# A change to a kernel

A Trainium2 kernel in Tile. Each change is traced through the code before it is run; then its result is given, and at the end why.

## The inputs

From the reference program:

~~~python
D_MODEL = 1024
BATCH = 1
SEQ = 2048
DEPTH = 1
D_PLE = 256
GRID_W = 64
D_NA = D_MODEL // 2
NA_HEADS = 8
NA_HEAD_DIM = D_NA // NA_HEADS
NA_WIN_H = 8
NA_WIN_W = 16
NA_QBLOCK_W = 16
NA_KBLOCK_W = 32
NA_BIAS_H = 2 * NA_WIN_H - 1
NA_BIAS_W = 2 * NA_WIN_W - 1
D_ML = D_MODEL - D_NA
ML_HEADS = 4
ML_HEAD_DIM = D_ML // ML_HEADS
ML_CONV = 5
ML_CHUNK = 128
N_GATES = 4 * ML_HEADS
D_IN = 3 * D_NA + 4 * D_ML + N_GATES
D_MIX = D_NA + D_ML
N_GROUPS = 4
EXPERTS_PER_GROUP = 8
N_EXPERTS = N_GROUPS * EXPERTS_PER_GROUP
TOP_K = 2
D_EXPERT = 512
MOE_BLOCK = 128
EPS = 1e-6
NEG_INF = -1e30
kernel_name = 'hybrid_na2d_mlstm_hmoe_encoder'
_drawn_inputs = setup_inputs
def setup_inputs(seed: int = 0) -> dict:
    key = jax.random.key(seed)
    ks = jax.random.split(key, 26)
    f32 = jnp.float32
    def nrm(k, shape, scale):
        return jax.random.normal(k, shape, f32) * scale
    def gain(k, shape):
        return 1.0 + nrm(k, shape, 0.02)
    f_bias = jnp.linspace(3.0, 6.0, ML_HEADS, dtype=f32)
    b_gate = jnp.concatenate([
        nrm(ks[2], (DEPTH, ML_HEADS), 0.1),
        f_bias + nrm(ks[3], (DEPTH, ML_HEADS), 0.1),
        nrm(ks[4], (DEPTH, ML_HEADS), 0.1),
        f_bias + nrm(ks[5], (DEPTH, ML_HEADS), 0.1)], axis=-1)
    return {
        'x': nrm(ks[0], (BATCH, SEQ, D_MODEL), 1.0),
        'p': nrm(ks[1], (DEPTH, BATCH, SEQ, D_PLE), 1.0),
        'w_in': nrm(ks[6], (DEPTH, D_MODEL, D_IN), D_MODEL ** -0.5),
        'b_gate': b_gate,
        'conv_w': nrm(ks[7], (DEPTH, ML_CONV, 2 * D_ML), ML_CONV ** -0.5),
        'conv_b': nrm(ks[8], (DEPTH, 2 * D_ML), 0.02),
        'rpb': nrm(ks[9], (DEPTH, NA_HEADS, NA_BIAS_H, NA_BIAS_W), 0.1),
        'g_na': gain(ks[10], (DEPTH, D_NA)),
        'g_ml': gain(ks[11], (DEPTH, D_ML)),
        'w_out': nrm(ks[12], (DEPTH, D_MIX, D_MODEL), D_MIX ** -0.5),
        'g_mix': gain(ks[13], (DEPTH, D_MODEL)),
        'g_moe': gain(ks[14], (DEPTH, D_MODEL)),
        'w_route_group': nrm(ks[15], (DEPTH, D_MODEL, N_GROUPS), D_MODEL ** -0.5),
        'b_route_group': nrm(ks[16], (DEPTH, N_GROUPS), 0.01),
        'w_route_expert': nrm(ks[17], (DEPTH, D_MODEL, N_EXPERTS), D_MODEL ** -0.5),
        'b_route_expert': nrm(ks[18], (DEPTH, N_EXPERTS), 0.01),
        'w_exp_gate': nrm(ks[19], (DEPTH, N_EXPERTS, D_MODEL, D_EXPERT), D_MODEL ** -0.5),
        'w_exp_up': nrm(ks[20], (DEPTH, N_EXPERTS, D_MODEL, D_EXPERT), D_MODEL ** -0.5),
        'w_exp_down': nrm(ks[21], (DEPTH, N_EXPERTS, D_EXPERT, D_MODEL), D_EXPERT ** -0.5),
        'g_ple': gain(ks[22], (DEPTH, D_MODEL)),
        'w_ple': nrm(ks[23], (DEPTH, D_PLE, D_MODEL), D_PLE ** -0.5),
        'w_ple_gate': nrm(ks[24], (DEPTH, D_MODEL, D_MODEL), D_MODEL ** -0.5),
        'g_final': gain(ks[25], (D_MODEL,)),
    }
def setup_inputs(seed=0):
    import zlib
    import numpy as np
    out = dict(_drawn_inputs(seed))
    spreads = {}
    factors = {'conv_b': 5.146,
     'g_na': 8.677,
     'g_ml': 16.028,
     'b_route_group': 29.642,
     'b_route_expert': 15.853,
     'g_ple': 64.0,
     'g_final': 7.855,
     'g_moe': 4.965}
    for name, (base, spread) in spreads.items():
        noise = np.random.default_rng([zlib.crc32(name.encode()), seed]).standard_normal(out[name].shape)
        drawn = base * np.exp(spread * noise) if base else spread * noise
        out[name] = jnp.asarray(drawn.astype(out[name].dtype))
    for name, factor in factors.items():
        out[name] = (out[name] * factor).astype(out[name].dtype)
    return out
~~~

## The kernel

This version passes the check below. Parts that the changes do not touch are left out, as marked.

~~~python
import math
from contextlib import ExitStack
import concourse.bass as bass
import concourse.tile as tile
from concourse import mybir
from concourse._compat import with_exitstack
F32 = mybir.dt.float32
R32 = mybir.dt.float32r
BF16 = mybir.dt.bfloat16
I32 = mybir.dt.int32
AF = mybir.ActivationFunctionType
OP = mybir.AluOpType
AX = mybir.AxisListType
PSUM = bass.MemoryType.PSUM
DRAM = bass.MemoryType.DRAM
S = 2048
D = 1024
EPS = 1e-6
NEG = -1e30
CONV = 5
def bcast_rows(ap, n, parts=128, off=0):
    return bass.AP(tensor=ap.tensor, offset=ap.offset + off, ap=[[0, parts], [1, n]])
@with_exitstack
def kernel_body(
    ctx: ExitStack, tc: tile.TileContext,
    x, p, w_in, b_gate, conv_w, conv_b, rpb, g_na, g_ml, w_out, g_mix, g_moe,
    w_route_group, b_route_group, w_route_expert, b_route_expert,
    w_exp_gate, w_exp_up, w_exp_down, g_ple, w_ple, w_ple_gate, g_final,
    na_hot, na_bad, out, stop=99,
):
# ... lines 31 to 33 left out
    w_in = w_in[0]
    dpool = ctx.enter_context(tc.tile_pool(name="scratch", bufs=1, space=DRAM))
    cpool = ctx.enter_context(tc.tile_pool(name="consts", bufs=1))
    q_s = dpool.tile([8, 128, S], F32, name="q_s")
    kh_s = dpool.tile([8, 64, S], F32, name="kh_s")
    kl_s = dpool.tile([8, 64, S], F32, name="kl_s")
    v_s = dpool.tile([S, 512], F32, name="v_s")
    qk_s = dpool.tile([1024, S], F32, name="qk_s")
    vm_s = dpool.tile([S, 512], F32, name="vm_s")
    so_s = dpool.tile([S, 512], F32, name="so_s")
# ... lines 44 to 47 left out
    y_s = dpool.tile([2 * S + NT * 128, D], F32, name="y_s")
    ji = cpool.tile([128, 128], I32, name="ji")
    nc.gpsimd.iota(ji, pattern=[[1, 128]], base=0, channel_multiplier=-1)
    ident = cpool.tile([128, 128], F32, name="ident")
    nc.vector.tensor_scalar(ident, ji, 0.0, None, op0=OP.is_equal)
# ... lines 53 to 56 left out
    def tok(c):
        return slice(c * 128, c * 128 + 128)
    def rsqrt(pool, ss, n, w):
# ... lines 60 to 67 left out
        for _ in range(3):
# ... lines 69 to 76 left out
    def rms_scale(pool, src, n, sq):
        ss = pool.tile([128, 1], F32, name="ss")
        nc.scalar.activation(sq, src, AF.Square, accum_out=ss)
        return rsqrt(pool, ss, n, 1)
    def split(hi, lo, src, sc=1.0):
        nc.scalar.activation(hi, src, AF.Copy, scale=sc)
        if sc == 1.0:
            nc.vector.tensor_tensor(lo, src, hi.bitcast(F32), op=OP.subtract)
        else:
            nc.vector.scalar_tensor_tensor(lo, src, sc, hi.bitcast(F32), op0=OP.mult, op1=OP.subtract)
    def sb(stack, name, bufs, side=None):
        return stack.enter_context(tc.tile_pool(name=name, bufs=bufs, side=side, reuse_waits="tile"))
    def psb(stack, name, bufs):
        return stack.enter_context(tc.tile_pool(name=name, bufs=bufs, space=PSUM, reuse_waits="tile"))
    RW = 1088
    rp_s = dpool.tile([8, 128, RW], F32, name="rp_s")
    yn_s = dpool.tile([S, 512], F32, name="yn_s")
    nm_s = dpool.tile([128, 128], F32, name="nm_s")
    wi_s = dpool.tile([128, 128], F32, name="wi_s")
    kn_s = dpool.tile([S, 512], F32, name="kn_s")
    cb_s = dpool.tile([16, 128, 516], F32, name="cb_s")
    h_s = dpool.tile([S, D], F32, name="h_s")
    t_s = dpool.tile([S, D], F32, name="t_s")
# ... lines 100 to 106 stand in the diff
    dcb = cpool.tile([128, 8, 16], F32, name="dcb")
    logit = cpool.tile([128, 16, 36], F32, name="logit")
    rev = cpool.tile([128, 128], F32, name="rev")
    ones = cpool.tile([128, 128], F32, name="ones")
    def gate_prep(gp, gps):
        j2 = gp.tile([128, 128], I32, name="j2", tag="g_b")
        nc.gpsimd.iota(j2, pattern=[[1, 128]], base=-127, channel_multiplier=1)
        nc.vector.tensor_scalar(rev, j2, 0.0, None, op0=OP.is_equal)
        nc.vector.memset(ones, 1.0)
        def T(nm, tag=None):
            return gp.tile([128, 128], F32, name=nm, tag=tag or nm)
        def P(shape):
            return gps.tile(shape, F32, name="gps", tag="mm")
        def local(src, nm):
            ps = P([128, 128])
            v = src.rearrange("p d h c -> p (d h c)")
            nc.tensor.matmul(ps[0:64], v[:, 0:64], ident, start=True, stop=True)
            nc.tensor.matmul(ps[64:128], v[:, 64:128], rev, start=True, stop=True)
            t = T(nm)
            nc.vector.tensor_copy(t, ps)
            return t
# ... lines 128 to 131 left out
        nc.scalar.activation(e, e, AF.Exp, scale=-1.0)
        z = T("g_z")
        nc.vector.tensor_scalar(z, e, 2.0, None, op0=OP.add)
        nc.vector.reciprocal(z, z)
# ... lines 136 to 151 left out
        pr = P([1, 2, 128])
        nc.tensor.matmul(pr[:, 0, :], cm, ident, start=True, stop=True)
        nc.tensor.matmul(pr[:, 1, :], b[:, 127:128], ident, start=True, stop=True)
        row = gp.tile([1, 2, 8, 16], F32, name="g_row")
        nc.vector.tensor_copy(row.rearrange("p a b c -> p a (b c)"), pr)
# ... lines 157 to 171 left out
        nc.scalar.activation(wi, nm, AF.Exp, bias=mc)
        ws = T("g_ws", "g_p")
        nc.scalar.activation(ws, u, AF.Exp, bias=nm[:, 127:128])
        gd = T("g_gd", "li")
        nc.vector.tensor_tensor(gd, b, M, op=OP.add)
        nc.scalar.activation(gd, gd, AF.Exp, scale=-1.0)
        dg = T("g_dg", "lf")
        nc.vector.tensor_scalar(dg, ident, wi[:, 127:128], None, op0=OP.mult)
        ps = P([128, 128])
        nc.tensor.matmul(ps, ones, dg, start=True, stop=True)
        nc.vector.tensor_copy(dcb.rearrange("p g c -> p (g c)"), ps)
        def turned(src):
            ps = P([128, 128])
            nc.tensor.transpose(ps, src, ident)
            t = gp.tile([128, 128], F32, name="g_t", bufs=2)
            nc.vector.tensor_copy(t, ps)
            return t
        for src, dst in ((u, u_c), (ws, ws_c), (gd, gd_c)):
            t = turned(src)
            ps = P([128, 64])
            nc.tensor.matmul(ps, rev, t[:, 64:128], start=True, stop=True)
            dv = dst.rearrange("p g c -> p (g c)")
            nc.vector.tensor_copy(dv[:, 0:64], t[:, 0:64])
            nc.vector.tensor_copy(dv[:, 64:128], ps)
        for src, dst in ((nm, nm_s), (wi, wi_s)):
            t = turned(src)
            ps = P([128, 128])
            nc.tensor.matmul(ps[64:128], t[:, 64:128], rev, start=True, stop=True)
            nc.vector.tensor_copy(src[64:128], ps[64:128])
            nc.sync.dma_start(dst, src)
    def na_phase(wk, psc):
        v_r = v_s.rearrange("(r c) d -> r c d", c=64)
# ... lines 204 to 284 stand in the diff
                                        axis=AX.X, op=OP.add)
            r = rsqrt(wk, ss.rearrange("p a b -> p (a b)"), 64, 16)
            rv = r.rearrange("p (a o) -> p a o", o=1).to_broadcast([128, 16, 64])
            ov = o_all.rearrange("p a (b d) -> p (a b) d", d=64)
            nc.vector.tensor_tensor(ov, ov, rv, op=OP.mult)
            g_ = gna[:, hg * 256:hg * 256 + 256].rearrange("p (o d) -> p o d", o=1).to_broadcast([128, 4, 256])
            nc.gpsimd.tensor_tensor(o_all, o_all, g_, op=OP.mult)
# ... lines 292 to 315 stand in the diff
        aT = {}
        def norm_block(xpool, ptp, b):
            hi = apool.tile([128, 8, 512], R32, name="a_hi", tag="a_hi")
            lo = apool.tile([128, 8, 512], R32, name="a_lo", tag="a_lo")
            aT[b] = (hi, lo)
            for t in range(4):
                r0 = b * 512 + t * 128
                xt = xpool.tile([128, D], F32, name="xt")
                nc.sync.dma_start(xt, x[r0:r0 + 128, :])
                xn = xpool.tile([128, D], F32, name="xn")
                r = rms_scale(xpool, xt, D, xn)
                nc.vector.scalar_tensor_tensor(xn, xt, r, gm, op0=OP.mult, op1=OP.mult)
                for k0 in (0, 4):
                    tp = ptp.tile([128, 4, 128], F32, name="tp")
                    for k in range(4):
                        nc.tensor.transpose(tp[:, k, :], xn[:, (k0 + k) * 128:(k0 + k + 1) * 128], ident)
                    split(hi[:, k0:k0 + 4, t * 128:(t + 1) * 128], lo[:, k0:k0 + 4, t * 128:(t + 1) * 128], tp)
        def col_group(W, ct, b):
            hi, lo = aT[b]
# ... lines 335 to 344 stand in the diff
            hi, lo = aT[b]
            ps = pmm.tile([128, 512], F32, name="mm")
# ... lines 347 to 355 stand in the diff
            for ct in range(2):
                h0 = u * 4 + ct * 2
                ps = col_group(W, ct, b)
                eh = pool.tile([128, 512], R32, name="eh")
                el = pool.tile([128, 512], R32, name="el")
                if is_k:
                    split(eh, el, ps)
                else:
                    perm = "p (c i j) -> p i c j"
                    split(eh.rearrange(perm, c=4, i=8), el.rearrange(perm, c=4, i=8),
                          ps.rearrange("p (i c j) -> p i c j", c=4, i=8))
                tk = slice(b * 512, b * 512 + 512)
                for j in range(2):
                    pr = slice(j * 64, j * 64 + 64)
                    dh, dl = (kh_s[h0 + j], kl_s[h0 + j]) if is_k else (q_s[h0 + j, 0:64], q_s[h0 + j, 64:128])
                    nc.scalar.dma_start(dh[:, tk], eh.bitcast(F32)[pr])
                    nc.gpsimd.dma_start(dl[:, tk], el.bitcast(F32)[pr])
        def do_v(W, u, b):
            for t in range(4):
                ps = row_group(W, 256, b, t)
                ev = epool.tile([128, 512], F32, name="ev")
                nc.scalar.activation(ev[:, :256], ps[:, :256], AF.Copy)
                r0 = b * 512 + t * 128
                nc.scalar.dma_start(v_s[r0:r0 + 128, u * 256:u * 256 + 256], ev[:, :256])
        def do_vog(W, u, b):
            c0 = u * 260
            for t in range(4):
                ps = row_group(W, 260, b, t)
                ev = epool.tile([128, 512], F32, name="ev")
                tt = b * 4 + t
                nv = max(0, min(512 - c0, 260))
                no = max(0, min(1024 - c0, 260)) - nv
                if nv:
                    nc.scalar.activation(ev[:, :nv], ps[:, :nv], AF.Copy)
                    nc.scalar.dma_start(vm_s[tok(tt), c0:c0 + nv], ev[:, :nv])
                if no:
                    oc = c0 + nv - 512
# ... lines 393 to 401 left out
        def do_mqk(W, u, b):
            for ct in range(2):
                c = u * 2 + ct
                z = epool.tile([128, 520], F32, name="z")
                o0 = 2 if b == 0 else 4
                if b == 0:
                    nc.vector.memset(z[:, 0:2], 0.0)
                else:
                    nc.vector.tensor_copy(z[:, 0:4], tail[:, c, :])
                if b == 3:
                    nc.vector.memset(z[:, 516:518], 0.0)
                ps = col_group(W, ct, b)
                nc.scalar.activation(z[:, o0:o0 + 512], ps, AF.Copy)
                if b < 3:
                    nc.vector.tensor_copy(tail[:, c, :], z[:, o0 + 508:o0 + 512])
                n = (510, 512, 512, 514)[b]
                t0 = 0 if b == 0 else b * 512 - 2
                acc = epool.tile([128, 520], F32, name="acc")
                nc.scalar.activation(acc[:, :n], z[:, 0:n], AF.Identity, bias=cb_[:, c:c + 1], scale=cw[:, 0, c:c + 1])
                for j in range(1, CONV):
                    nc.vector.scalar_tensor_tensor(acc[:, :n], z[:, j:j + n], cw[:, j, c:c + 1], acc[:, :n],
                                                   op0=OP.mult, op1=OP.add)
                nc.scalar.activation(z[:, :n], acc[:, :n], AF.Sigmoid)
                sc = 128.0 ** -0.5 if c < 4 else 1.0
# ... lines 426 to 431 stand in the diff
            nc.sync.dma_start(gm, bcast_rows(g_mix, D))
            def unit(kind, u):
                if kind == "q":
                    return load_w(u * 256, 256, 0.125), lambda W, b: do_qk(W, u, b, xpool, False)
                if kind == "k":
                    return load_w(512 + u * 256, 256), lambda W, b: do_qk(W, u, b, xpool, True)
                if kind == "v":
                    return load_w(1024 + u * 256, 256), lambda W, b: do_v(W, u, b)
                if kind == "g":
                    return load_w(2560 + u * 260, 260), lambda W, b: do_vog(W, u, b)
                return load_w(1536 + u * 256, 256), lambda W, b: do_mqk(W, u, b)
            def run(units, blocks):
                us = [unit(*u) for u in units]
                for b in blocks:
                    for W, f in us:
                        f(W, b)
            norm_block(xpool, ptp, 0)
            Wq = unit("q", 0)
            norm_block(xpool, ptp, 1)
            nc.sync.dma_start(gml, bcast_rows(g_ml, 512))
            for j in range(CONV):
                nc.sync.dma_start(cw[:, j, :], conv_w[0, j].rearrange("(c p) -> p c", p=128))
            nc.sync.dma_start(cb_, conv_b[0].rearrange("(c p) -> p c", p=128))
            rt = xpool.tile([8, 26, 32], F32, name="xt")
            nc.vector.memset(rt, 0.0)
            nc.sync.dma_start(rt[:, 5:20, 0:31], rpb[0])
            for i in range(8):
                nc.sync.dma_start(bass.AP(tensor=rp_s.tensor, offset=rp_s.offset + i * (16 * RW + 32),
                                          ap=[[128 * RW, 8], [RW + 1, 16], [1, 832]]),
                                  rt.rearrange("h (o a) b -> h o (a b)", o=1).to_broadcast([8, 16, 832]))
            for b in (0, 1):
                Wq[1](Wq[0], b)
            for u in (("q", 1), ("k", 0), ("k", 1), ("v", 0), ("v", 1), ("g", 0), ("g", 1), ("g", 2), ("g", 3),
                      ("m", 0), ("m", 1)):
                run([u], (0, 1))
            run([("m", 2), ("m", 3)], (0, 1))
            norm_block(xpool, ptp, 2)
            norm_block(xpool, ptp, 3)
            run([("q", 0), ("q", 1)], (2, 3))
# ... lines 471 to 487 stand in the diff
    for k in range(8):
        raw = wopool.tile([128, D], F32, name="wo_raw", bufs=1)
        nc.sync.dma_start(raw, w_out[0, k * 128:(k + 1) * 128, :])
        hi = wopool.tile([128, D], R32, name="wo_hi", bufs=8)
        lo = wopool.tile([128, D], R32, name="wo_lo", bufs=8)
        split(hi, lo, raw)
        his.append(hi)
        los.append(lo)
    if stop <= 2:
        return
    with ExitStack() as ph:
        lc = sb(ph, "l_c", 1)
        lw = sb(ph, "l_w", 2)
        pqk = psb(ph, "l_qk", 1)
        pnd = psb(ph, "l_nd", 2)
        pst = psb(ph, "l_st", 1)
        pmm = psb(ph, "l_mm", 3)
        ptp = psb(ph, "l_tp", 1)
        mk = []
        for d, op in ((0, OP.is_lt), (1, OP.is_gt)):
            m = lc.tile([128, 1, 128], F32, name=f"mk{d}")
            nc.vector.tensor_scalar(m[:, 0, :], ji, 0.0, NEG, op0=op, op1=OP.mult)
            mk.append(m.to_broadcast([128, 4, 128]))
# ... lines 511 to 521 left out
        def new_state(d, cc, C, kn, v1):
            vw = lw.tile([128, 4, 129], F32, name="vw")
            wv = ws_c[:, d * 4:d * 4 + 4, cc:cc + 1]
            nc.gpsimd.tensor_tensor(vw, v1, wv.to_broadcast([128, 4, 129]), op=OP.mult)
# ... lines 526 to 541 left out
        for c in range(15, -1, -1):
# ... lines 543 to 546 left out
            for h in range(4):
                nc.tensor.transpose(ps[:, h, :], kT[:, h, :], ident)
            kn = lw.tile([128, 4, 128], F32, name="kn")
            nc.scalar.activation(kn, ps, AF.Copy)
# ... lines 551 to 554 left out
        def attend(c, C):
# ... lines 556 to 568 left out
            for d in range(2):
                cc = c if d == 0 else 15 - c
                bc = lw.tile([128, 4, 128], F32, name="bc")
                nc.sync.dma_start(bc, bass.AP(tensor=nm_s.tensor, offset=nm_s.offset + (d * 64 + cc) * 128,
                                              ap=[[0, 128], [2048, 4], [1, 128]]))
                qw = lw.tile([128, 4, 128], F32, name="qw")
                nc.sync.dma_start(qw, bass.AP(tensor=wi_s.tensor, offset=wi_s.offset + (d * 64 + cc) * 128,
# ... lines 576 to 579 left out
                for h in range(4):
                    nc.scalar.activation(E[:, h, :], bc[:, h, :], AF.Exp, bias=u_c[:, d * 4 + h, cc:cc + 1])
# ... lines 582 to 585 left out
                for hp_ in range(2):
# ... lines 587 to 591 left out
                    nds.append(nd)
# ... lines 593 to 596 left out
                    nc.vector.reciprocal(dv, dv)
                    for j in range(2):
                        h = hp_ * 2 + j
                        src = nd[:, j, 0:128]
                        if d == 0:
                            nc.scalar.activation(hf[:, h, :], src, AF.Copy, scale=dn[:, h:h + 1])
# ... lines 603 to 608 left out
        def mixed(c, hf):
# ... lines 610 to 614 left out
            sq = lw.tile([128, 128], F32, name="sq_m", bufs=1)
            for h in range(4):
                nc.scalar.activation(sq, hf[:, h, :], AF.Square, accum_out=ss[:, h:h + 1])
# ... lines 618 to 621 left out
            yh = lw.tile([128, 8, 128], R32, name="yh")
            yl = lw.tile([128, 8, 128], R32, name="yl")
            for k0 in (0, 4):
                ty = pmm.tile([128, 4, 128], F32, name="mm")
                for j in range(4):
                    src = yn[:, j * 128:j * 128 + 128] if k0 == 0 else hf[:, j, :]
                    nc.tensor.transpose(ty[:, j, :], src, ident)
                split(yh[:, k0:k0 + 4, :], yl[:, k0:k0 + 4, :], ty)
            return yh, yl
        def project(c, yh, yl):
            hx = lw.tile([128, D], F32, name="hx")
            nc.sync.dma_start(hx, x[tok(c), :])
            for c2 in range(2):
                ps = pmm.tile([128, 512], F32, name="mm")
                cs = slice(c2 * 512, c2 * 512 + 512)
                m = 0
                for k in range(8):
                    for a_, w_ in ((yh, his[k]), (yh, los[k]), (yl, his[k])):
                        nc.tensor.matmul(ps, a_[:, k, :], w_[:, cs], start=(m == 0), stop=(m == 23))
                        m += 1
                nc.vector.tensor_tensor(hx[:, cs], ps, hx[:, cs], op=OP.add)
# ... lines 643 to 648 left out
        def route(c, tn):
            tT = lw.tile([128, 8, 128], F32, name="tT", bufs=1)
            for k0 in (0, 4):
                tp = ptp.tile([128, 4, 128], F32, name="tp")
                for k in range(4):
                    nc.tensor.transpose(tp[:, k, :], tn[:, (k0 + k) * 128:(k0 + k + 1) * 128], ident)
                nc.scalar.activation(tT[:, k0:k0 + 4, :], tp, AF.Copy)
            lg = pmm.tile([128, 36], F32, name="mm")
# ... lines 657 to 680 left out
    with ExitStack() as ph:
        pp = sb(ph, "p_w", 2, "right")
        pps = psb(ph, "p_ps", 2)
        rp = sb(ph, "r_w", 1, "right")
        rps = psb(ph, "r_ps", 1)
        def rt3(nm, n=32):
            return rp.tile([128, 16, n], F32, name=nm)
        def b3(ap, n):
            return ap.rearrange("p (c o) -> p c o", o=1).to_broadcast([128, 16, n])
        def be(ap, n=32):
            return ap.rearrange("p (o e) -> p o e", o=1).to_broadcast([128, 16, n])
# ... lines 692 to 701 left out
        nc.gpsimd.iota(dump, pattern=[[128, NT]], base=2 * S + 1, channel_multiplier=1,
# ... lines 703 to 725 left out
        nc.scalar.activation(gl, gl, AF.Exp)
        gs = red("gs", gl, OP.add)
        nc.vector.tensor_scalar(og, og, 1.0, 1e30, op0=OP.subtract, op1=OP.mult)
        for g in range(4):
            ev = el[:, :, g * 8:g * 8 + 8]
            tt(ev, ev, og[:, :, g:g + 1].to_broadcast([128, 16, 8]), OP.add)
        m1, oh1 = first_max("f1", el, 32)
        el2 = rt3("el2")
        nc.vector.scalar_tensor_tensor(el2, oh1, NEG, el, op0=OP.mult, op1=OP.add)
# ... lines 735 to 738 left out
        nc.scalar.activation(el2, el2, AF.Exp)
        zs = red("zs", el2, OP.add)
        tt(m2, m2, m1, OP.subtract)
        nc.scalar.activation(m2, m2, AF.Exp)
        nc.vector.reciprocal(zs, zs)
        tt(m2, m2, zs, OP.mult)
        tt(m1, m2, zs, OP.add)
        nc.vector.reciprocal(m1, m1)
        nc.vector.reciprocal(gs, gs)
# ... lines 748 to 767 left out
        ka = key.rearrange("p (e o) -> p e o", o=1).to_broadcast([128, 32, 32])
        kb = key.rearrange("p (o e) -> p o e", o=1).to_broadcast([128, 32, 32])
# ... lines 770 to 797 left out
        sl = rt3("sl")
        tt(sl, pos, be(cap), OP.is_lt)
        tt(sl, sl, be(ab), OP.mult)
        tt(sl, sl, be(bb), OP.add)
        tt(sl, sl, pos, OP.add)
# ... lines 803 to 822 left out
        for kk, o_ in enumerate((oh1, oh2)):
            tt(o_, o_, sl, OP.mult)
# ... lines 825 to 843 left out
        nc.vector.tensor_scalar(idx, idx, S - 1, None, op0=OP.bitwise_and)
# ... lines 845 to 849 left out
        wph = pp.tile([128, 2, D], R32, name="wph", bufs=1)
        wpl = pp.tile([128, 2, D], R32, name="wpl", bufs=1)
        split(wph, wpl, wpr)
        for c in range(16):
            pt = pp.tile([128, 256], F32, name="pt_p")
            nc.sync.dma_start(pt, p[0, 0, tok(c), :])
            tp = pps.tile([128, 2, 128], F32, name="ptp")
            for k in range(2):
                nc.tensor.transpose(tp[:, k, :], pt[:, k * 128:k * 128 + 128], ident)
            th = pp.tile([128, 2, 128], R32, name="pth")
            tl = pp.tile([128, 2, 128], R32, name="ptl")
            split(th, tl, tp)
            po = pp.tile([128, D], F32, name="po_p")
            for c2 in range(2):
                ps = pps.tile([128, 512], F32, name="pmm")
                cs = slice(c2 * 512, c2 * 512 + 512)
                m = 0
                for k in range(2):
                    for a_, w_ in ((th, wph), (th, wpl), (tl, wph)):
                        nc.tensor.matmul(ps, a_[:, k, :], w_[:, k, cs], start=(m == 0), stop=(m == 5))
                        m += 1
                nc.scalar.activation(po[:, cs], ps, AF.Copy)
            nc.scalar.dma_start(ple_s[tok(c), :], po)
    if stop <= 4:
        return
    with ExitStack() as ph:
        NPC = 14
        wp = ph.enter_context(tc.tile_pool(name="m_w", reuse_waits="tile", bufs=NPC))
        pgu = ph.enter_context(tc.tile_pool(name="m_gu", reuse_waits="tile", bufs=4, space=PSUM))
        ptr = ph.enter_context(tc.tile_pool(name="m_tr", reuse_waits="tile", bufs=2, space=PSUM))
        py = ph.enter_context(tc.tile_pool(name="m_y", reuse_waits="tile", bufs=2, space=PSUM))
        def piece(src):
            raw = wp.tile([128, D], F32, name="m_raw", tag="m_raw", bufs=4)
            nc.sync.dma_start(raw.rearrange("p (k c) -> p k c", k=src.shape[1]), src)
            hi = wp.tile([128, D], R32, name="m_hi", tag="m_hi")
            lo = wp.tile([128, D], R32, name="m_lo", tag="m_lo")
            split(hi, lo, raw)
            return hi, lo
        def expert(ev):
            out_ = []
            for w_, rows in ((w_exp_gate, 256), (w_exp_up, 256), (w_exp_down, 128)):
                out_.append([piece(w_[0, bass.ds(ev, 1), k * rows:(k + 1) * rows, :]
                                   .rearrange("o (k p) f -> p (o k) f", p=128)) for k in range(4)])
            return out_
        def transposed(pool, src, n, nm, bufs):
            hi = pool.tile([128, n, 128], R32, name=nm + "h", bufs=bufs)
            lo = pool.tile([128, n, 128], R32, name=nm + "l", bufs=bufs)
            for k0 in range(0, n, 4):
                tp = ptr.tile([128, 4, 128], F32, name="tr")
                for k in range(4):
                    nc.tensor.transpose(tp[:, k, :], src[:, (k0 + k) * 128:(k0 + k + 1) * 128], ident)
                split(hi[:, k0:k0 + 4, :], lo[:, k0:k0 + 4, :], tp)
            return hi, lo
        def prod(pairs, pieces, w, c0):
            per = D // w
            n = per * len(pieces)
            for q, (wh, wl) in enumerate(pieces):
                for ps, hi, lo in pairs:
                    for kk in range(per):
                        k = q * per + kk
                        o = kk * w + c0
                        for i, (a_, w_) in enumerate(((hi, wh), (hi, wl), (lo, wh))):
                            nc.tensor.matmul(ps, a_[:, k, :], w_[:, o:o + 512], start=(k == 0 and i == 0),
                                             stop=(k == n - 1 and i == 2))
        with tc.tile_pool(name="m_x", reuse_waits="tile", bufs=2) as mp:
            scat = []
            def blocks(weights, ixs_, dsts, again=False):
                xs = []
                for ix in ixs_:
                    xg = mp.tile([128, D], F32, name="xg", bufs=3)
                    nc.gpsimd.indirect_dma_start(out=xg, out_offset=None, in_=t_s,
                                                 in_offset=bass.IndirectOffsetOnAxis(ap=ix, axis=0))
                    xs.append(transposed(mp, xg, 8, "x", 4))
# ... lines 923 to 925 left out
                for ps, _, _ in gps_:
                    hs = mp.tile([128, 512], F32, name="hs", bufs=3)
                    nc.scalar.activation(hs, ps, AF.Silu)
                    hss.append(hs)
                ups_ = [(pgu.tile([128, 512], F32, name="gu"), xh, xl) for xh, xl in xs]
                prod(ups_, weights[1], 512, 0)
                for hs, (ps, _, _), ds_ in zip(hss, ups_, dsts):
# ... lines 933 to 935 left out
                    for c2 in range(2):
                        ps_y = py.tile([128, 512], F32, name="py")
                        prod([(ps_y, hh, hl)], weights[2], 1024, c2 * 512)
                        nc.scalar.activation(yo[:, c2 * 512:c2 * 512 + 512], ps_y, AF.Copy)
                    st = nc.gpsimd.indirect_dma_start(
                        out=y_s, out_offset=bass.IndirectOffsetOnAxis(ap=ds_, axis=0), in_=yo, in_offset=None)
                    if not again:
                        for o_ in scat:
                            tc.declare_no_dep(st.ins, o_.ins, reason="every slot has a row of its own")
                        scat.append(st)
            nov = nc.values_load(novr[0:1, 0:1], min_val=0, max_val=NOV)
            with tc.For_i(0, nov) as j:
                oe = mp.tile([1, 1], I32, name="oe")
                nc.vector.tensor_copy(oe, oid[0:1, bass.ds(j, 1)])
                ov_ = nc.sync.value_load(oe[0:1, 0:1], min_val=0, max_val=31)
                ox = mp.tile([128, 1], I32, name="ox")
                nc.vector.tensor_copy(ox, idx[:, bass.ds(j + NB, 1)])
                od = mp.tile([128, 1], I32, name="od")
                nc.vector.tensor_copy(od, dst[:, bass.ds(j + NB, 1)])
# ... lines 955 to 957 left out
            for r in range(N2):
                order.append(r)
# ... lines 960 to 962 left out
            for r in order:
                ev = nc.sync.value_load(eid[0:1, r:r + 1], min_val=0, max_val=31)
                b0 = r + min(r, N2) + min(r, N3)
                bks = [b0 + j for j in range(1 + (r < N2) + (r < N3))]
# ... lines 967 to 969 left out
        ep = ph.enter_context(tc.tile_pool(name="e_x", reuse_waits="tile", bufs=2))
# ... lines 971 to 975 left out
        def ple_in(c):
# ... lines 977 to 980 left out
            for r0, w_ in ((0, w1), (S, w2)):
                yg = ep.tile([128, D], F32, name="yg")
                nc.sync.dma_start(yg, y_s[r0 + c * 128:r0 + c * 128 + 128, :])
                nc.vector.scalar_tensor_tensor(h, yg, w_[:, c:c + 1], h, op0=OP.mult, op1=OP.add)
# ... lines 985 to 988 left out
        def ple_out(c, h, pl, nh, nl):
            n_ = ep.tile([128, D], F32, name="n3")
            for c2 in range(2):
                ps = pgu.tile([128, 512], F32, name="gu")
                prod([(ps, nh, nl)], wg, 1024, c2 * 512)
                cs = slice(c2 * 512, c2 * 512 + 512)
                nc.scalar.activation(n_[:, cs], ps, AF.Sigmoid)
            nc.vector.tensor_tensor(n_, n_, pl, op=OP.mult)
            nc.vector.tensor_tensor(h, h, n_, op=OP.add)
            r = rms_scale(ep, h, D, n_)
            nc.vector.scalar_tensor_tensor(n_, h, r, gfi, op0=OP.mult, op1=OP.mult)
            nc.gpsimd.dma_start(out[tok(c), :], n_)
        st = {}
        for c in range(17):
            if c < 16:
                st[c] = ple_in(c)
            if c >= 1:
                ple_out(c - 1, *st.pop(c - 1))
_INS = ['x', 'p', 'w_in', 'b_gate', 'conv_w', 'conv_b', 'rpb', 'g_na', 'g_ml', 'w_out', 'g_mix', 'g_moe',
        'w_route_group', 'b_route_group', 'w_route_expert', 'b_route_expert',
# ... lines 1009 to 1030 stand in the diff
    arrays['na_hot'], arrays['na_bad'] = _na_consts()
    return arrays
def kernel(**inputs):
    import concourse.bacc as bacc
    from concourse.bass_utils import run_bass_kernel_spmd
    nc = bacc.Bacc("TRN2", target_bir_lowering=False, num_devices=1)
    arrays, args = {}, []
    for name, a in host_arrays(inputs).items():
        arrays[f"in_{name}_dram"] = a
        args.append(nc.dram_tensor(f"in_{name}_dram", a.shape, mybir.dt.from_np(a.dtype), kind="ExternalInput").ap())
    args.append(nc.dram_tensor("out_0_dram", (1, S, D), F32, kind="ExternalOutput").ap())
    with tile.TileContext(nc, schedule_with_timeline_sim=True) as tc:
        kernel_body(tc, *args)
    r = run_bass_kernel_spmd(nc, [arrays], core_ids=[0])
    return r.results[0]["out_0_dram"]
~~~

## The check

Each version is built for the chip and then run in the instruction-level simulator with its race detector on. The run must end, and the outputs must be finite and agree with the reference within bounds. A version can fail by a data race, a semaphore race, a deadlock, NaN or inf, wrong values, a read of memory that it has not written, or a refusal by the build. The simulator fills memory that was never written with NaN and refuses most reads of bytes that still belong to an earlier tile. Tile gives a tile its slot at its first write; tiles of one tag take their slots in the order in which the code first writes them, while other ready work may be reordered; a deadlock over slots is found when the kernel is built.

## Change 1, to the kernel above

~~~diff
--- before.py
+++ after.py
@@ -100,7 +100,7 @@
     ple_s = dpool.tile([S, D], F32, name="ple_s")
     KC0 = (0, 8, 24, 32)
     CT = (0, 1, 1, 2)
-    RB = ((0, 0, 12, 0, 0), (8, 4, 16, 1, -4), (16, 12, 16, 1, -4), (24, 20, 12, 2, -4))
+    RB = ((0, 0, 12, 0), (8, 4, 16, -4), (16, 12, 16, -4), (24, 20, 12, -4))
     u_c = cpool.tile([128, 8, 16], F32, name="u_c")
     ws_c = cpool.tile([128, 8, 16], F32, name="ws_c")
     gd_c = cpool.tile([128, 8, 16], F32, name="gd_c")
@@ -204,81 +204,84 @@
         qhs, kls = [], []
         for i in range(2):
             qhs.append(wk.tile([128, 512], R32, name=f"qh{i}", bufs=1))
-            kls.append(wk.tile([128, 1024], R32, name=f"kl{i}", bufs=1))
-            nc.gpsimd.dma_start(qhs[i][64:120, :], na_hot)
+            kls.append(wk.tile([128, 1280], R32, name=f"kl{i}", bufs=1))
+            nc.gpsimd.dma_start(qhs[i][64:128, :], na_hot[i])
         gna = wk.tile([128, 512], F32, name="gna", bufs=1)
         nc.sync.dma_start(gna, bcast_rows(g_na, 512))
-        def row_block(rb):
-            r0, k0, nr, rtype, dk = RB[rb]
+        def unit(rb, hg, h, K0, kd, kl, bt, vL, o_all):
+            r0, k0, nr, dk = RB[rb]
             n = nr * 32
             nch = n // 128
-            if rb != 2:
-                for i in range(2):
-                    nc.gpsimd.dma_start(kls[i][64:120, :], na_bad[rtype])
-            for h in range(8):
-                if h % 4 == 0:
-                    o_all = wk.tile([128, 4, 256], F32, name="o_all")
-                    vL = []
+            qt = wk.tile([128, 512], R32, name="qt")
+            nc.gpsimd.dma_start(qt, q_s[h, :, r0 * 64:r0 * 64 + 512])
+            qh = qhs[rb % 2]
+            nc.gpsimd.dma_start(qh[0:64, :], q_s[h, 0:64, r0 * 64:r0 * 64 + 512])
+            po = psc.tile([128, 4, 64], F32, name="po", bufs=1)
+            mn = wk.tile([128, 4], F32, name="mn")
+            sm = wk.tile([128, 4], F32, name="sm")
+            kv = kd.rearrange("p (i c) -> p i c", c=64)
+            lv = kl.rearrange("p (i c) -> p i c", c=64)
+            rl = k0 - K0
+            for cb in range(4):
+                sc = psc.tile([128, 512], F32, name="sc")
+                qc = slice(cb * 128, cb * 128 + 128)
+                kc = slice(KC0[cb], KC0[cb] + 32)
+                nc.tensor.matmul(sc[:, :n], qt[:, qc], kv[:, rl:rl + nr, kc], start=True, stop=False)
+                nc.tensor.matmul(sc[:, :n], qh[:, qc], lv[:, rl:rl + nr, kc], start=False, stop=True)
+                pt = wk.tile([128, 512], F32, name="pt", tag="pt", bufs=3)
+                b0 = (dk + 4) * 32 + 16 - 8 * CT[cb]
+                nc.vector.tensor_tensor_reduce(pt[:, :n], sc[:, :n], bt[:, b0:b0 + n], -1.0, 3e38,
+                                               op0=OP.add, op1=OP.min, accum_out=mn[:, cb:cb + 1])
+                nc.scalar.activation(pt[:, :n], pt[:, :n], AF.Exp, bias=mn[:, cb:cb + 1], scale=-1.0,
+                                     accum_out=sm[:, cb:cb + 1])
+                tp = psc.tile([128, 4, 128], F32, name="tp")
+                for c in range(nch):
+                    nc.tensor.transpose(tp[:, c, :], pt[:, c * 128:(c + 1) * 128], ident)
+                pT = wk.tile([128, 4, 128], F32, name="pT")
+                if cb % 2:
+                    nc.vector.tensor_copy(pT[:, :nch, :], tp[:, :nch, :])
+                else:
+                    nc.scalar.activation(pT[:, :nch, :], tp[:, :nch, :], AF.Copy)
+                for c in range(nch):
+                    nc.tensor.matmul(po[:, cb, :], pT[:, c, :], vL[rl // 4 + c][cb][:, (h % 4) * 64:(h % 4) * 64 + 64],
+                                     start=(c == 0), stop=(c == nch - 1))
+            rs = wk.tile([128, 4, 1], F32, name="rs")
+            nc.vector.reciprocal(rs[:, :, 0], sm)
+            hc = (h % 4) * 64
+            nc.vector.tensor_tensor(o_all[:, :, hc:hc + 64], po, rs.to_broadcast([128, 4, 64]), op=OP.mult)
+            if h % 4 == 3:
+                finish(o_all, r0, hg)
+        def row_blocks(pr):
+            K0 = 12 * pr
+            for i in range(2):
+                nc.gpsimd.dma_start(kls[i][64:128, :], na_bad[pr])
+            for hg in range(2):
+                vL = []
+                for rg in range(5):
+                    r_ = K0 + 4 * rg
+                    vL.append([])
                     for cb in range(4):
-                        t = wk.tile([128, 4, 256], F32, name="vL", tag="vL", bufs=4)
-                        for rg in range(nch):
-                            r_ = k0 + 4 * rg
-                            nc.sync.dma_start(t[:, rg, :],
-                                              v_r[r_:r_ + 4, KC0[cb]:KC0[cb] + 32, h * 64:h * 64 + 256])
-                        vL.append(t)
-                qt = wk.tile([128, 512], R32, name="qt")
-                nc.gpsimd.dma_start(qt, q_s[h, :, r0 * 64:r0 * 64 + 512])
-                kd = wk.tile([128, 1024], R32, name="kd")
-                qh, kl = qhs[h % 2], kls[h % 2]
-                nc.gpsimd.dma_start(qh[0:64, :], q_s[h, 0:64, r0 * 64:r0 * 64 + 512])
-                ksl = slice(k0 * 64, (k0 + nr) * 64)
-                kh = kh_s[h, :, ksl]
-                nc.gpsimd.dma_start(kd[:, :nr * 64], bass.AP(tensor=kh.tensor, offset=kh.offset,
-                                                             ap=[[0, 2], [S, 64], [1, nr * 64]]))
-                nc.gpsimd.dma_start(kl[0:64, :nr * 64], kl_s[h, :, ksl])
-                bias = wk.tile([128, 3, 512], F32, name="bt")
-                off = h * 128 * RW + (dk + 12) * 32 - 1
-                nc.sync.dma_start(bias[:, :, :n], bass.AP(tensor=rp_s.tensor, offset=rp_s.offset + off,
-                                                          ap=[[RW, 128], [8, 3], [1, n]]))
-                po = psc.tile([128, 4, 64], F32, name="po", bufs=1)
-                mn = wk.tile([128, 4], F32, name="mn")
-                sm = wk.tile([128, 4], F32, name="sm")
-                kv = kd.rearrange("p (i c) -> p i c", c=64)
-                lv = kl.rearrange("p (i c) -> p i c", c=64)
-                for cb in range(4):
-                    sc = psc.tile([128, 512], F32, name="sc")
-                    q_ = qt[:, cb * 128:cb * 128 + 128]
-                    kc = slice(KC0[cb], KC0[cb] + 32)
-                    nc.tensor.matmul(sc[:, :n], q_, kv[:, :nr, kc], start=True, stop=False)
-                    nc.tensor.matmul(sc[:, :n], qh[0:120, cb * 128:cb * 128 + 128], lv[0:120, :nr, kc],
-                                     start=False, stop=True)
-                    s_ = wk.tile([128, 512], F32, name="s_", tag="s_", bufs=3)
-                    nc.vector.tensor_tensor_reduce(s_[:, :n], sc[:, :n], bias[:, 2 - CT[cb], :n], -1.0, 3e38,
-                                                   op0=OP.add, op1=OP.min, accum_out=mn[:, cb:cb + 1])
-                    pt = s_
-                    nc.scalar.activation(pt[:, :n], s_[:, :n], AF.Exp, bias=mn[:, cb:cb + 1], scale=-1.0,
-                                         accum_out=sm[:, cb:cb + 1])
-                    tp = psc.tile([128, 4, 128], F32, name="tp")
-                    for c in range(nch):
-                        nc.tensor.transpose(tp[:, c, :], pt[:, c * 128:(c + 1) * 128], ident)
-                    pT = wk.tile([128, 4, 128], F32, name="pT")
-                    if cb % 2:
-                        nc.vector.tensor_copy(pT[:, :nch, :], tp[:, :nch, :])
-                    else:
-                        nc.scalar.activation(pT[:, :nch, :], tp[:, :nch, :], AF.Copy)
-                    for c in range(nch):
-                        nc.tensor.matmul(po[:, cb, :], pT[:, c, :], vL[cb][:, c, (h % 4) * 64:(h % 4) * 64 + 64],
-                                         start=(c == 0), stop=(c == nch - 1))
-                rs = wk.tile([128, 4, 1], F32, name="rs")
-                nc.vector.reciprocal(rs[:, :, 0], sm)
-                hc = (h % 4) * 64
-                nc.vector.tensor_tensor(o_all[:, :, hc:hc + 64], po, rs.to_broadcast([128, 4, 64]), op=OP.mult)
-                if h % 4 == 3:
-                    finish(o_all, r0, h // 4)
+                        t = wk.tile([128, 256], F32, name="vL", tag="vL", bufs=22)
+                        nc.sync.dma_start(t, v_r[r_:r_ + 4, KC0[cb]:KC0[cb] + 32, hg * 256:hg * 256 + 256])
+                        vL[-1].append(t)
+                os_ = [wk.tile([128, 4, 256], F32, name="o_all", bufs=3) for _ in range(2)]
+                for h in range(hg * 4, hg * 4 + 4):
+                    kd = wk.tile([128, 1280], R32, name="kd")
+                    kl = kls[h % 2]
+                    ksl = slice(K0 * 64, K0 * 64 + 1280)
+                    kh = kh_s[h, :, ksl]
+                    nc.gpsimd.dma_start(kd, bass.AP(tensor=kh.tensor, offset=kh.offset,
+                                                    ap=[[0, 2], [S, 64], [1, 1280]]))
+                    nc.gpsimd.dma_start(kl[0:64, :], kl_s[h, :, ksl])
+                    bt = wk.tile([128, 528], F32, name="bt")
+                    nc.sync.dma_start(bt, bass.AP(tensor=rp_s.tensor, offset=rp_s.offset + h * 128 * RW + 255,
+                                                  ap=[[RW, 128], [1, 528]]))
+                    for j in range(2):
+                        unit(pr * 2 + j, hg, h, K0, kd, kl, bt, vL, os_[j])
         def finish(o_all, r0, hg):
             ss = wk.tile([128, 4, 4], F32, name="ss_o")
             for cp in range(2):
-                sq = wk.tile([128, 8, 64], F32, name="sq_o", tag="s_", bufs=3)
+                sq = wk.tile([128, 8, 64], F32, name="sq_o", tag="pt", bufs=3)
                 nc.scalar.activation(sq.rearrange("p a b -> p (a b)"),
                                      o_all[:, cp * 2:cp * 2 + 2, :].rearrange("p a b -> p (a b)"), AF.Square)
                 nc.vector.tensor_reduce(ss[:, cp * 2:cp * 2 + 2, :].rearrange("p a b -> p (a b)"), sq,
@@ -292,24 +295,25 @@
             for cb in range(4):
                 nc.gpsimd.dma_start(yv[r0:r0 + 8, cb * 16:cb * 16 + 16, hg * 256:hg * 256 + 256], o_all[:, cb, :])
         yv = yn_s.rearrange("(r c) d -> r c d", c=64)
-        return row_block
+        return row_blocks
     wo = ExitStack()
     with ExitStack() as ph:
         apool = sb(ph, "a_act", 2)
-        wpool = sb(ph, "a_w", 4)
         epool = sb(ph, "a_ev", 2)
         pmm = psb(ph, "a_mm", 3)
         gml = epool.tile([128, 512], F32, name="gml", bufs=1)
         cw = epool.tile([128, CONV, 8], F32, name="cw", bufs=1)
         cb_ = epool.tile([128, 8], F32, name="cb_", bufs=1)
         tail = epool.tile([128, 8, 4], F32, name="tail", bufs=1)
+        wpools = []
         def load_w(c0, w, sc=1.0):
+            wpool = wpools[-1]
             pieces = []
-            for k0 in (0, 4):
-                raw = wpool.tile([128, 4, w], F32, name="w_raw", tag="w_raw", bufs=2)
-                nc.sync.dma_start(raw, w_in[k0 * 128:(k0 + 4) * 128, c0:c0 + w].rearrange("(k p) c -> p k c", p=128))
-                hi = wpool.tile([128, 4, w], R32, name="w_hi", tag="w_hi")
-                lo = wpool.tile([128, 4, w], R32, name="w_lo", tag="w_lo")
+            for k0 in range(0, 8, 2):
+                raw = wpool.tile([128, 2, w], F32, name="w_raw", tag="w_raw", bufs=3)
+                nc.sync.dma_start(raw, w_in[k0 * 128:(k0 + 2) * 128, c0:c0 + w].rearrange("(k p) c -> p k c", p=128))
+                hi = wpool.tile([128, 2, w], R32, name="w_hi", tag="w_hi")
+                lo = wpool.tile([128, 2, w], R32, name="w_lo", tag="w_lo")
                 split(hi, lo, raw, sc)
                 pieces.append((hi, lo))
             return pieces
@@ -335,10 +339,10 @@
             ps = pmm.tile([128, 512], F32, name="mm")
             n = 0
             for k in range(8):
-                wh, wl = W[k // 4]
+                wh, wl = W[k // 2]
                 sl = slice(ct * 128, ct * 128 + 128)
                 for w_, a_ in ((wh, hi), (wh, lo), (wl, hi)):
-                    nc.tensor.matmul(ps, w_[:, k % 4, sl], a_[:, k, :], start=(n == 0), stop=(n == 23))
+                    nc.tensor.matmul(ps, w_[:, k % 2, sl], a_[:, k, :], start=(n == 0), stop=(n == 23))
                     n += 1
             return ps
         def row_group(W, w, b, t):
@@ -347,9 +351,9 @@
             n = 0
             sl = slice(t * 128, t * 128 + 128)
             for k in range(8):
-                wh, wl = W[k // 4]
+                wh, wl = W[k // 2]
                 for w_, a_ in ((wh, hi), (wl, hi), (wh, lo)):
-                    nc.tensor.matmul(ps[:, :w], a_[:, k, sl], w_[:, k % 4, :w], start=(n == 0), stop=(n == 23))
+                    nc.tensor.matmul(ps[:, :w], a_[:, k, sl], w_[:, k % 2, :w], start=(n == 0), stop=(n == 23))
                     n += 1
             return ps
         def do_qk(W, u, b, pool, is_k):
@@ -426,6 +430,7 @@
                 nc.vector.scalar_tensor_tensor(acc[:, :n], acc[:, :n], sc, z[:, :n], op0=OP.mult, op1=OP.mult)
                 nc.gpsimd.dma_start(qk_s[c * 128:c * 128 + 128, t0:t0 + n], acc[:, :n])
         with ExitStack() as p0:
+            wpools.append(sb(p0, "a_w0", 8))
             xpool = sb(p0, "a_x", 2)
             ptp = psb(p0, "a_tp", 2)
             gm = xpool.tile([128, D], F32, name="gm", bufs=1)
@@ -471,17 +476,16 @@
             for u in (("k", 0), ("k", 1), ("v", 0), ("v", 1)):
                 run([u], (2, 3))
         gw = sb(ph, "g_w", 1)
+        wpools.append(sb(ph, "a_w1", 6))
         na = ExitStack()
-        row_block = na_phase(sb(na, "n_w", 2, "right"), psb(na, "n_sc", 2))
-        for rb in range(2):
-            row_block(rb)
+        row_blocks = na_phase(sb(na, "n_w", 2, "right"), psb(na, "n_sc", 2))
+        row_blocks(0)
         for u in range(4):
             run([("g", u)], (2, 3))
         gate_prep(gw, pmm)
         for u in range(4):
             run([("m", u)], (2, 3))
-        for rb in range(2, 4):
-            row_block(rb)
+        row_blocks(1)
         na.close()
     wopool = sb(wo, "wo", 2, "right")
     his, los = [], []
@@ -1009,22 +1013,23 @@
         'w_exp_gate', 'w_exp_up', 'w_exp_down', 'g_ple', 'w_ple', 'w_ple_gate', 'g_final']
 def _na_consts():
     import numpy as np
-    hot = np.zeros((56, 4, 8, 16), np.float32)
-    bad = np.zeros((3, 56, 16, 64), np.float32)
+    hot = np.zeros((2, 64, 4, 8, 16), np.float32)
+    bad = np.zeros((2, 64, 20, 64), np.float32)
+    for j in range(2):
+        for i in range(8):
+            hot[j, 8 * j + i, :, i, :] = 1
     for cb, (g, kc0) in enumerate(((0, 0), (1, 8), (2, 24), (0, 32))):
-        for i in range(8):
-            hot[i, cb, i, :] = 1
         kc = kc0 + np.arange(32)
         for j in range(16):
-            hot[8 + 16 * g + j, cb, :, j] = 1
+            hot[:, 16 + 16 * g + j, cb, :, j] = 1
             cs = np.clip(16 * cb + j - 8, 0, 48)
-            bad[:, 8 + 16 * g + j, :, kc0:kc0 + 32] = np.where((kc >= cs) & (kc < cs + 16), 0, NEG)
-    for a, (r0, k0, nr) in enumerate(((0, 0, 12), (8, 4, 16), (24, 20, 12))):
-        kr = k0 + np.arange(nr)
-        for i in range(8):
-            rs = np.clip(r0 + i - 4, 0, 24)
-            bad[a, i, :nr, :] = np.where((kr >= rs) & (kr < rs + 8), 0, NEG)[:, None]
-    return hot.reshape(56, 512), bad.reshape(3, 56, 1024)
+            bad[:, 16 + 16 * g + j, :, kc0:kc0 + 32] = np.where((kc >= cs) & (kc < cs + 16), 0, NEG)
+    for a in range(2):
+        kr = 12 * a + np.arange(20)
+        for i in range(16):
+            rs = np.clip(16 * a + i - 4, 0, 24)
+            bad[a, i] = np.where((kr >= rs) & (kr < rs + 8), 0, NEG)[:, None]
+    return hot.reshape(2, 64, 512), bad.reshape(2, 64, 1280)
 def host_arrays(inputs):
     import numpy as np
     arrays = {n: np.ascontiguousarray(inputs[n]) for n in _INS}
~~~

### Trace

1. The diff, hunk by hunk.
 - `RB` loses its type column.
 - `na_phase`: `kls` grows to [128,1280], and the mask rows become partitions 64:128. `row_block` becomes `unit` plus `row_blocks(pr)`, which shares `kd`, `kl`, `bt` and `vL` between two row blocks. `vL` becomes [128,256] with bufs=22, `o_all` gets bufs=3, `bt` is [128,528], and tag `s_` becomes `pt`.
 - `load_w` makes four pieces of two k-blocks, from `a_w0` (bufs 8, inside `p0`) or `a_w1` (bufs 6, after it). `col_group` and `row_group` index `k // 2`, `k % 2`.
 - The schedule becomes `row_blocks(0)` and `row_blocks(1)`.
 - `_na_consts` returns (2,64,512) and (2,64,1280).

2. Row indices. With `K0 = 12 * pr`, pr=0 loads rows 0 to 19 and pr=1 loads rows 12 to 31. `rl = k0 - K0` gives rb0 0 (12 rows), rb1 4 (16, ending at 20), rb2 0 (16), rb3 8 (12, ending at 20). So `kv[:, rl:rl+nr, kc]` stays inside 20 rows. The slice `K0*64 : K0*64+1280` ends at 1280 or 2048, and S is 2048. For `vL[rl // 4 + c]`, rb0 uses 0..2, rb1 1..4, rb2 0..3 and rb3 2..4, with five groups present. Group rg starts at row K0+4rg, and K0+rl is k0, so chunk c is rows k0+4c as the transposed `pt` columns require. In bounds and aligned.

3. Does the bias window still select the same elements? Old start within a partition: `(dk + 12) * 32 - 1` + 8(2−CT) = 32dk+399−8CT. New: 255 + `(dk + 4) * 32 + 16 - 8 * CT[cb]` = 32dk+399−8CT. They are equal. Largest end: dk=0, CT=0 gives 144+384 = 528; dk=−4, CT=0 gives 16+512 = 528. Smallest start is 0, at dk=−4, CT=2. The `bt` tile holds exactly 528.

4. Is every `rp_s` element that `bt` reads written? The fill puts 832 elements in partition 16i+k at 32i+k. The latest start is 7·32+15 = 239 and the earliest end is 832. The read covers 255 to 783. Every byte was written in `p0`, before `na_phase` is called.

5. Masks. `qhs[rb % 2]` has `hot[j]`, whose rows 8j..8j+7 select the query row, and rows 16 to 63 hold the three column groups. 16+48 = 64 rows fills partitions 64:128, so the 128-partition operands `qh[:, qc]` and `lv` contain no unwritten partition: 0:64 come from the per-unit and per-head DMAs, 64:128 from the constants. For pr=1, i=9: row 25, rs=21, window 21..28, inside rb3's 20..31. For pr=0, i=0: window 0..7; i=15: rs=11, window 11..18, inside rb1's 4..19. The other block's eight rows meet zeros in `hot`, and 0 × −1e30 is finite zero. A key masked twice gets −2e30, which is finite in fp32. Column groups 0 and 3 share rows but occupy `kc` 0..31 and 32..63. The broadcasts (20,1) into (20,64) and (32,) into (2,20,32) are legal. The host shapes match `na_hot[i]` and `na_bad[pr]`.

6. Can a rewrite overtake a reader in the single-buffer tiles? `qh[0:64, :]` is rewritten at every unit with the same rb%2, `kl[0:64, :]` at every second head, and `kls[i][64:128, :]` at pr=1. Each is an access to a named tile whose earlier matmul reads were traced, so the write-after-read edge and its semaphore are generated. `unit` for j=0 and j=1 both read `kl` before the head h+2 DMA is traced. No unordered access remains here.

7. Slots of `vL`. For hg=0, 20 tiles take 20 of 22 slots. For hg=1, tiles 0 and 1 take the spare ones, and tile 2 needs tile 0 of hg=0 released. That tile's last reader is the h=3, j=0 unit, traced earlier, and it needs nothing from hg=1. The `bt` loads for heads 0..3, also on `nc.sync`, come before those DMAs in the code. The last set, pr=1 hg=1, follows the same pattern. No cycle.

8. Slots of `o_all`. Two tiles per hg with 3 slots: hg=0 takes slots 0 and 1, first written at h=0, j=0 and then j=1. In hg=1, j=0 takes slot 2, and j=1 needs the first tile, which ends in `finish` at h=3, j=0, before any hg=1 unit. Both tiles of `os_` get slots only at first write, so the early `tile()` call holds nothing. `kd` and `bt` live for one head with two slots each. `pt` and `sq_o` share 3 slots, both 2048 bytes. This closes.

9. Weight pieces. `for k0 in range(0, 8, 2)` gives four pieces of k-blocks 2q, 2q+1; `W[k // 2]` with `k % 2` returns block k: k=0 is (0,0), k=3 (1,1), k=7 (3,1). In `p0`, runs with two units, such as `("m", 2), ("m", 3)`, hold 8 pieces at once and bufs is 8. After `p0` every `run` holds one unit, 4 pieces of 6; the next unit's third piece waits for the first piece's block-3 matmuls, all traced before. `raw` is dead after its split, with 3 slots. `wpools[-1]` is read at the call, so units after `p0` use `a_w1` and never the closed pool.

10. Space. The `p0` weight pool goes from 33280+8320 to 33280+6240 bytes. Later it is 12·2080+6240 = 31200 against 41600, down 10400. In `n_w`: `kls` +2048, `kd` +2048, `vL` +6144 (22528 against 16384), `o_all` +4096, `bt` −8064 (4224 against 12288); net +6272. Both phases shrink.
 PSUM: `mm` 3, `sc` 2, `tp` 2 and `po` 1 make eight banks. `sc` at 512 fp32 fills one bank, the limit the Trainium skill gives for a matmul output.

11. Operands and DRAM order. The `vL` DMA pairs a [4,32,256] source with 128×256 destination rows, 128 partitions each. `kd` receives [2,64,1280] in 128 partitions. The float32r loads come from `nc.gpsimd`; the Trainium skill puts casting DMAs on that queue only. `tensor_tensor_reduce` reads one PSUM input, `sc`, and one SBUF input, `bt`, within the limit of one. `row_blocks(0)` reads K and V up to row 19, beyond the first two token blocks, but `p0` runs k and v for blocks 2 and 3 before it. `finish` covers r0 = 0, 8, 16, 24 for both hg, so `yn_s` is complete.

12. Weighing. Indices, masks, bias window, slots and space all close. The riskiest new access is the shared bias tile, closed by `b0 = (dk + 4) * 32 + 16 - 8 * CT[cb]` ending at exactly 528; next is the `vL` rotation through 22 slots, closed by its readers being traced first. Lines 31 to 33 and 393 to 401 are not shown; nothing printed points to a conflict there. The forecast is a pass.

Verdict before the run: it passes the check (chance of passing: 86 in 100).

### Result

The version passed the check.

## Why change 1 passed

A near version deadlocked:

~~~text
DeadlockException: Deadlock detected!
Tile w_hi_2976 (needed by I-2978, InstActivation from kernel.py::82) is waiting for a slot of tag 'w_hi' (without tag= or offset=, a tile's tag is its name) of pool 'a_w' (bufs=6); all of that tag's slots are held by w_hi_2940, w_hi_2946, w_hi_2952, w_hi_2958, w_hi_2964, w_hi_2970.
Tile w_raw_3564 (needed by I-3565, InstDMACopy from kernel.py::313) is waiting for a slot of tag 'w_raw' (without tag= or offset=, a tile's tag is its name) of pool 'a_w' (bufs=3); all of that tag's slots are held by w_raw_2974, w_raw_2980, w_raw_3558.
[cut]
~~~

From that version to this one:

~~~diff
--- before.py
+++ after.py
@@ -300,5 +300,4 @@
     with ExitStack() as ph:
         apool = sb(ph, "a_act", 2)
-        wpool = sb(ph, "a_w", 6)
         epool = sb(ph, "a_ev", 2)
         pmm = psb(ph, "a_mm", 3)
@@ -307,5 +306,7 @@
         cb_ = epool.tile([128, 8], F32, name="cb_", bufs=1)
         tail = epool.tile([128, 8, 4], F32, name="tail", bufs=1)
+        wpools = []
         def load_w(c0, w, sc=1.0):
+            wpool = wpools[-1]
             pieces = []
             for k0 in range(0, 8, 2):
@@ -430,4 +431,5 @@
                 nc.gpsimd.dma_start(qk_s[c * 128:c * 128 + 128, t0:t0 + n], acc[:, :n])
         with ExitStack() as p0:
+            wpools.append(sb(p0, "a_w0", 8))
             xpool = sb(p0, "a_x", 2)
             ptp = psb(p0, "a_tp", 2)
@@ -475,4 +477,5 @@
                 run([u], (2, 3))
         gw = sb(ph, "g_w", 1)
+        wpools.append(sb(ph, "a_w1", 6))
         na = ExitStack()
         row_blocks = na_phase(sb(na, "n_w", 2, "right"), psb(na, "n_sc", 2))
~~~

The risky place is the run that keeps two units of weights alive. `run` builds every unit first, `us = [unit(*u) for u in units]`, and then loops over blocks, so `run([("m", 2), ("m", 3)], (0, 1))` and `run([("q", 0), ("q", 1)], (2, 3))` need 2 × 4 = 8 pieces of `w_hi` and of `w_lo` together. The version that passes gives them `sb(p0, "a_w0", 8)`.

The near version had one pool, `a_w`, with 6. Its message lists six holders and `w_hi_2976` as the seventh: likely four pieces of the first unit and two of the second, at its third piece. The first unit's slots come free only after its second block. By code order the second unit's two first-block tiles come before it. They can start on the two pieces that are there, but then wait for the missing ones, and so hold two of the three `mm` slots and, in `do_mqk`, both `z` slots. The first unit's second block then gets one `mm` tile that it cannot copy out, and never finishes. That closes the cycle; the message names slots, not this chain, and the run is likely `("m", 2), ("m", 3)`, the first with two units. `w_raw_2974` and `w_raw_2980` wait behind it, which blocks `w_raw_3564`.

After `p0` each `run` takes one unit, so `sb(ph, "a_w1", 6)` holds 4 pieces and two of the next. The deciding rule, slots at first write in code order per tag, is that of the check; the message shows its effect.

The trace in hindsight. The forecast was right. Step 9 decided it: it counted eight pieces at once for the two-unit runs against bufs 8, and four of six after `p0`. The counts that bear on it recompute: 8 pieces, 31200 bytes for the later pool, a net 6272 for `n_w`, and a bias window that ends at 528. Step 9 did not say what would happen with fewer slots; the near version's message shows it. The pass settles the doubt of step 7 about the `vL` slots at the build, and that of step 5 about the masks in the simulator only; a chip was not run. Step 12 set aside the left-out lines without resting on them.

To carry over. When weights are cut into smaller pieces, count the pieces alive at once in the run that loads several units before its block loop, and compare that count with the pool's bufs in each phase that uses it.
